# A change to a kernel

A Trainium2 kernel in raw Bass. Each change is traced through the code before it is run; then its result is given, and at the end why.

## The inputs

From the reference program:

~~~python
D_MODEL = 1024
BATCH = 1
SEQ = 512
DEPTH = 1
D_MIX = D_MODEL
M_HEADS = 4
M_DH = D_MODEL // 8
M_WIDTH = M_HEADS * M_DH
CONV_W = 4
CHUNK = 64
A_HEADS = 8
A_DH = D_MODEL // 16
A_WIDTH = A_HEADS * A_DH
IDX_HEADS = 8
IDX_DH = 64
TOPK_MAX = 256
Q_BLOCK = 128
P_HEADS = 8
N_KEYS = 128
N_EXPERTS = N_KEYS * N_KEYS
P_DK = 128
P_TOPK = 16
P_TOK_BLOCK = 128
EPS = 1e-6
_COL_SIZES = (M_WIDTH, M_WIDTH, M_WIDTH, M_WIDTH, M_HEADS, M_HEADS,
              A_WIDTH, A_DH, A_DH, IDX_HEADS * IDX_DH, IDX_DH, IDX_HEADS)
D_IN = 4 * M_WIDTH + 2 * M_HEADS + A_WIDTH + 2 * A_DH + IDX_HEADS * IDX_DH + IDX_DH + IDX_HEADS
F_GATE_OFFSET = 4 * M_WIDTH + M_HEADS
kernel_name = "hymba_mlstm_dsa_peer_block"
_drawn_inputs = setup_inputs
def setup_inputs(seed: int = 0) -> dict:
    key = jax.random.key(seed)
    ks = jax.random.split(key, 20)
    f32 = jnp.float32
    D = D_MODEL
    nrm = lambda k, s: jax.random.normal(k, s, f32)
    x = nrm(ks[0], (BATCH, SEQ, D))
    c = nrm(ks[1], (BATCH, D))
    w_ada = nrm(ks[2], (DEPTH, D, 6 * D)) * (0.5 * D ** -0.5)
    b_ada = nrm(ks[3], (DEPTH, 6 * D)) * 0.02
    norm1_g = 1.0 + 0.02 * nrm(ks[4], (DEPTH, D))
    w_in = nrm(ks[5], (DEPTH, D, D_IN)) * D ** -0.5
    f_bias = jnp.linspace(3.0, 6.0, M_HEADS, dtype=f32)
    b_in = (0.02 * nrm(ks[6], (DEPTH, D_IN))).at[:, F_GATE_OFFSET:F_GATE_OFFSET + M_HEADS].add(f_bias)
    conv_qk = nrm(ks[7], (DEPTH, CONV_W, 2 * M_WIDTH)) * CONV_W ** -0.5
    out_norm_m = 1.0 + 0.02 * nrm(ks[8], (DEPTH, M_WIDTH))
    out_norm_a = 1.0 + 0.02 * nrm(ks[9], (DEPTH, A_WIDTH))
    w_out = nrm(ks[10], (DEPTH, D_MIX, D)) * D_MIX ** -0.5
    norm2_g = 1.0 + 0.02 * nrm(ks[11], (DEPTH, D))
    w_peer_q = nrm(ks[12], (DEPTH, D, P_HEADS * P_DK)) * D ** -0.5
    peer_sub_keys = nrm(ks[13], (DEPTH, P_HEADS, 2, N_KEYS, P_DK // 2)) * (P_DK // 2) ** -0.5
    peer_u = nrm(ks[14], (DEPTH, N_EXPERTS, D)) * D ** -0.5
    peer_v = nrm(ks[15], (DEPTH, N_EXPERTS, D)) * P_HEADS ** -0.5
    final_g = 1.0 + 0.02 * nrm(ks[16], (D,))
    return {"x": x, "c": c, "w_ada": w_ada, "b_ada": b_ada, "norm1_g": norm1_g,
            "w_in": w_in, "b_in": b_in, "conv_qk": conv_qk, "out_norm_m": out_norm_m,
            "out_norm_a": out_norm_a, "w_out": w_out, "norm2_g": norm2_g,
            "w_peer_q": w_peer_q, "peer_sub_keys": peer_sub_keys, "peer_u": peer_u,
            "peer_v": peer_v, "final_g": final_g}
def setup_inputs(seed=0):
    import zlib
    import numpy as np
    out = dict(_drawn_inputs(seed))
    spreads = {}
    factors = {'norm1_g': 4.634,
     'out_norm_m': 79.053,
     'out_norm_a': 49.317,
     'norm2_g': 25.204,
     'final_g': 26.175}
    for name, (base, spread) in spreads.items():
        noise = np.random.default_rng([zlib.crc32(name.encode()), seed]).standard_normal(out[name].shape)
        drawn = base * np.exp(spread * noise) if base else spread * noise
        out[name] = __import__('jax').numpy.asarray(drawn.astype(out[name].dtype))
    for name, factor in factors.items():
        out[name] = (out[name] * factor).astype(out[name].dtype)
    return out
~~~

## The kernel

This version passes the check below. Parts that the changes do not touch are left out, as marked.

~~~python
import concourse.bass as bass
from concourse import mybir
from contextlib import ExitStack
D = 1024
T = 512
P = 128
KB = D // P
NT = T // P
CONV_W = 4
M_HEADS, M_DH = 4, 128
A_HEADS, A_DH = 8, 64
IDX_HEADS = 8
N_SEL = 128
P_HEADS, N_KEYS, P_TOPK = 8, 128, 16
EPS = 1e-6
Z_IQ, Z_IK, Z_MISC, Z_MQ, Z_MK, Z_AQ, Z_AK, Z_MV, Z_MO = 0, 4, 5, 6, 10, 14, 18, 19, 23
Z_TILES = 27
Z_HEAD = 6
ADA_HEAD, ADA_CHUNKS = 8, 24
MISC_MI, MISC_IW, MISC_MF, MISC_AV = 0, 8, 32, 64
C_C, C_BADA, C_N1, C_BIN, C_CONV = 0, 8, 56, 64, 91
C_OUTN, C_N2, C_FG, C_END = 123, 131, 139, 147
GROUPS = 4
GI = N_KEYS // GROUPS
UNIT = 512
RAW_SLOTS, SPLIT_SLOTS = 4, 2
ZU, OU, QU, EU = 2 * Z_TILES, 2 * KB, 2 * KB, 2 * GI
UNITS = ZU + OU + QU + 2 * GROUPS * EU
GT = 8
NEG, TAKEN = -1e30, -3e30
def stream_order():
    order = [("z", 0, ZU), ("o", 0, OU), ("q", 0, QU), ("u", 0, EU), ("u", 1, EU)]
    for g in range(GROUPS - 2):
        order += [("v", g, EU), ("u", g + 2, EU)]
    order += [("v", GROUPS - 2, EU), ("v", GROUPS - 1, EU)]
    first, at = {}, 0
    for name, g, n in order:
        first[name, g] = at
        at += n
    return order, first
class Steps:
    def __init__(self, eng, sem):
        self.eng, self.sem, self.n, self.turn, self.skipped = eng, sem, 0, None, 0
    def did(self, ins):
        ins.then_inc(self.sem, 1)
        self.n += 1
    def settle(self, back=0):
        n = self.n - back
        self.eng.wait_ge(self.sem, n if self.turn is None else self.turn + (n - self.skipped))
    def do(self, ins):
        self.did(ins)
        self.settle()
    def loop(self, start, end, per):
        return _StepLoop(self, start, end, per)
class Rounds(Steps):
    def turn_over(self):
        self.settle()
        self.eng.sem_clear(self.sem)
        self.n = 0
class _StepLoop:
    def __init__(self, steps, start, end, per):
        self.s, self.start, self.end, self.per = steps, start, end, per
    def __enter__(self):
        self.ctx = self.s.eng.Fori(self.start, self.end)
        i = self.ctx.__enter__()
        self.before = self.s.n
        self.s.turn, self.s.skipped = i * self.per, self.start * self.per
        return i
    def __exit__(self, *error):
        assert error[0] or self.s.n - self.before == self.per, (self.s.n - self.before, self.per)
        self.s.turn = None
        self.s.n = self.before + self.per * (self.end - self.start)
        return self.ctx.__exit__(*error)
def build_layer(nc, x_t, cols_in, wada_in, stream_in, keys_in, out):
    fp32, fp32r, u32, bf16 = mybir.dt.float32, mybir.dt.float32r, mybir.dt.uint32, mybir.dt.bfloat16
    ALU, ACT, AX = mybir.AluOpType, mybir.ActivationFunctionType, mybir.AxisListType
    ds = bass.ds
    ORDER, FIRST = stream_order()
    x2_dram = nc.dram_tensor("x2_dram", [P, KB, T], fp32, kind="Internal").ap()
    part_dram = nc.dram_tensor("part_dram", [GROUPS - 1, KB, P, T], fp32, kind="Internal").ap()
    BASE = 16512
    def at(name, shape, offset, dt=fp32):
        size = 2 if dt == bf16 else 4
        for n in shape[1:]:
            size *= n
        assert BASE + offset + size <= 229344, (name, offset, size)
        return nc.alloc_sbuf_tensor_at(name, shape, dt, offset=BASE + offset)
# ... lines 88 to 109 left out
    iota = at("iota", [P, N_KEYS], C0 + 864)
    ones = at("ones", [P, P], C0 + 1376)
    ident = at("ident", [P, P], C0 + 1888)
    silu_c = at("silu_c", [P, KB], C0 + 2400)
    key_rep = at("key_rep", [P, N_KEYS, GT], C0 + 2432, bf16)
    def fa(name, shape, offset, dt=fp32):
        return at(name, shape, 4 * offset, dt)
    def fb(name, shape, offset, dt=fp32):
        return at(name, shape, B0 + 4 * offset, dt)
    x = fa("x", [P, KB, T], 0)
    z = fa("z", [P, Z_TILES, T], 4096)
    ada_w0 = fa("ada_w0", [P, ADA_HEAD, KB, 256], 16384)
    ada_w = fa("ada_w", [P, 3, KB, 256], 17920)
    qk = fa("qk", [P, 2 * M_HEADS, T], 24064)
    mask = fa("mask", [P, 1280], 28160)
    score = fa("score", [P, 1152], 29440)
    misc_t = fa("misc_t", [P, NT, P], 30592)
    relu = fa("relu", [P, 2, T], 31104)
    emm = fa("emm", [P, NT, M_HEADS], 32128)
    wcol = fa("wcol", [P, NT, M_HEADS], 32144)
    den = fa("den", [P, NT, M_HEADS], 32160)
    hrs = fa("hrs", [P, NT, M_HEADS], 32176)
    best8 = fb("best8", [P, 3 * 8], 6144)
    s_max = fa("s_max", [P, 2], 32200)
    s_sum = fa("s_sum", [P, 2], 32208)
    s_neg = fa("s_neg", [P, 2], 32216)
    o_rs = fa("o_rs", [P, A_HEADS], 32224)
    v_aug = fa("v_aug", [P, NT, M_HEADS, M_DH + 1], 17920)
    num = fa("num", [P, NT, M_HEADS, M_DH + 1], 17920 + 2064)
    decay = fa("decay", [P, 1280], 17920 + 4128)
    hm = fa("hm", [P, NT, M_HEADS, M_DH], 4096 + T * Z_MQ)
    hm2 = fa("hm2", [P, NT, M_HEADS, M_DH], 4096 + T * Z_MK)
    h_tmp = fa("h_tmp", [P, KB, T], 4096)
    rstd = fa("rstd", [P, T], 4096 + T * KB)
    sq = fa("sq", [P, KB, T], 4096 + T * (KB + 1))
    prob = fb("prob", [P, 2, T], 0)
    prob_t = fb("prob_t", [P, 2, NT, P], 1024)
    att = fb("att", [P, A_HEADS, A_DH], 2048)
    att2 = fb("att2", [P, A_HEADS, A_DH], 2560)
    rows = fb("rows", [P, 5, T], 3072)
    R_LF, R_B, R_W, R_MX, R_M = range(5)
    sel = fb("sel", [P, M_HEADS, P], 5632)
    q_t = fa("q_t", [P, P_HEADS, T], 4096)
    s12 = fa("s12", [P, NT * P_HEADS, 2, N_KEYS], 16384)
# ... lines 154 to 168 left out
    bank = [nc.alloc_psum_tensor(f"bank{i}", [P, 512], fp32) for i in range(8)]
    ctx = ExitStack()
    with ctx:
        names = {}
        def S(name):
            if name not in names:
                names[name] = ctx.enter_context(nc.semaphore(name))
            return names[name]
        raw_ready = [S(f"raw_ready{i}") for i in range(RAW_SLOTS)]
        block = ctx.enter_context(nc.Block())
        tile_bank = bank[0:2]
        gate_bank = bank[2:4]
        sum_bank = bank[4:8]
        V_TR = Z_MV + 3
        TILE0 = {("z", 0): 0, ("o", 0): Z_TILES, ("q", 0): Z_TILES + KB}
        for g in range(GROUPS):
            TILE0["u", g] = Z_TILES + 2 * KB + g * GI
        @block.sync
        def _(sp):
            sp.wait_ge(S("x_in"), 16)
            for c in range(ADA_HEAD):
                sp.dma_start(ada_w0[:, c, :, :], wada_in[c]).then_inc(S(f"ada_head{c}"), 16)
            for n in range(RAW_SLOTS):
                sp.dma_start(raw[:, n, :], stream_in[n]).then_inc(raw_ready[n], 16)
            def refill(n, slot):
                sp.wait_ge(S("w_split"), n - (RAW_SLOTS - 1))
                src = stream_in[n] if isinstance(n, int) else stream_in[ds(n, 1), :, :].rearrange("a p f -> (a p) f")
                sp.dma_start(raw[:, slot, :], src).then_inc(raw_ready[slot], 16)
            def refills(first, end):
                turns = (end - first) // RAW_SLOTS
                if turns:
                    with sp.Fori(0, turns) as i:
                        for s in range(RAW_SLOTS):
                            refill(i * RAW_SLOTS + (first + s), (first + s) % RAW_SLOTS)
                for n in range(first + turns * RAW_SLOTS, end):
                    refill(n, n % RAW_SLOTS)
# ... lines 205 to 225 left out
            refills(at + 4 * KB, UNITS)
        def coef_lows(eng, own, subtract, g, other=None, halfway=(), beside=None):
            first, buf = FIRST["v", g], (g % 2) * GI
            def clow(k, s, i1):
                eng.wait_ge(S(f"c_high{g}"), k + 1)
                src = coef[:, i1, :] if isinstance(i1, int) else coef[:, ds(i1, 1), :]
                subtract(c_lo[:, s % SPLIT_SLOTS, :], src, c_hi[:, s % SPLIT_SLOTS, :].bitcast(fp32), ALU.subtract
                         ).then_inc(S(f"c_split{g}"), 1)
# ... lines 234 to 257 left out
        def _(pool):
# ... lines 259 to 271 left out
            def norm_low(n):
                for k in range(KB):
                    pool.wait_ge(S("h_high"), KB * n + k + 1)
                    pool.tensor_tensor(hs_lo[:, k, :], h_tmp[:, k, :], hs_hi[:, k, :].bitcast(fp32), ALU.subtract
                                       ).then_inc(S("h_low"), 1)
            def low(n, slot):
                pool.wait_ge(S("w_high"), n + 1)
                pool.tensor_tensor(w_lo[:, slot % SPLIT_SLOTS, :], raw[:, slot % RAW_SLOTS, :],
                                   w_hi[:, slot % SPLIT_SLOTS, :].bitcast(fp32), ALU.subtract).then_inc(S("w_split"), 1)
            def lows(first, count):
                with pool.Fori(0, count // 4) as i:
                    for u in range(4):
                        low(i * 4 + (first + u), first + u)
                for n in range(first + count // 4 * 4, first + count):
                    low(n, n)
# ... lines 287 to 308 left out
            for g in range(GROUPS):
# ... lines 310 to 312 left out
                elif g < GROUPS - 1:
                    lows(first + 2, EU)
                else:
                    lows(first + 2, EU - 4)
                    low(UNITS - 2, UNITS - 2)
# ... lines 318 to 321 left out
        def _(act):
            own = Steps(act, S("act_own"))
            A = act.activation
            act.dma_start(cols[:, :], cols_in).then_inc(S("cols_in"), 16)
            act.dma_start(x[:, :, :], x_t).then_inc(S("x_in"), 16)
            def ada_load(c):
                act.wait_ge(S("ada_used"), max(c - 2, ADA_HEAD))
                act.dma_start(ada_w[:, c % 3, :, :], wada_in[c]).then_inc(S(f"ada_in{c % 3}"), 16)
            act.wait_ge(S("cols_in"), 16)
            A(silu_c[:, :], cols[:, C_C:C_C + KB], ACT.Silu).then_inc(S("c_silu"), 1)
            act.wait_ge(S("x_in"), 16)
            for k in range(KB):
                A(sq[:, k, :], x[:, k, :], ACT.Square).then_inc(S("x_sq"), 1)
            act.sem_inc(S("tile_out"), 2)
            def high_at(i, slot, free=True):
                if free:
                    act.wait_ge(S("unit_done"), i * 4 + (slot - 1) if i is not None else slot - 1)
                full = 16 * (slot // RAW_SLOTS + 1)
                act.wait_ge(raw_ready[slot % RAW_SLOTS], i * 16 + full if i is not None else full)
                A(w_hi[:, slot % SPLIT_SLOTS, :], raw[:, slot % RAW_SLOTS, :], ACT.Copy).then_inc(S("w_high"), 1)
            def norm_high(n):
                act.wait_ge(S("mean_ready"), n + 1)
                A(rstd[:, :], rstd[:, :], ACT.Sqrt).then_inc(S("root_ready"), 1)
                for k in range(KB):
                    act.wait_ge(S("h_ready"), KB * n + k + 1)
                    A(hs_hi[:, k, :], h_tmp[:, k, :], ACT.Copy).then_inc(S("h_high"), 1)
            norm_high(0)
            high_at(None, 0, False)
            high_at(None, 1, False)
            def z_out(t, bankno):
                act.wait_ge(S("unit_done"), t * 2 + 2)
                dst = z[:, t, :] if isinstance(t, int) else z[:, ds(t, 1), :]
                b = cols[:, C_BIN + t:C_BIN + t + 1] if isinstance(t, int) else cols[:, ds(t + C_BIN, 1)]
                A(dst, tile_bank[bankno][:, :], ACT.Identity, bias=b).then_inc(S("tile_out"), 1)
            act.wait_ge(S("h_low"), KB)
            for c in range(ADA_HEAD, ADA_HEAD + 3):
                ada_load(c)
            with act.Fori(0, Z_HEAD // 2) as i:
                for j in range(2):
                    high_at(i, 2 * j + 2)
                    high_at(i, 2 * j + 3)
                    z_out(i * 2 + j, j)
            idx_tiles = [t for t in range(1, NT) for h in range(IDX_HEADS)]
            for t in range(Z_HEAD, Z_TILES):
                high_at(None, 2 * t + 2)
                high_at(None, 2 * t + 3)
                z_out(t, t % 2)
                if t == Z_HEAD:
                    act.wait_ge(S("misc_tr"), 1)
                    A(misc_t[:, :, :], bank[3][:, :].rearrange("p (t c) -> p t c", t=NT), ACT.Copy
                      ).then_inc(S("misc_ready"), 1)
                for n in range(4 * (t - Z_HEAD - 1), 4 * (t - Z_HEAD)):
                    if 0 <= n < len(idx_tiles):
                        w = (idx_tiles[n] + 1) * P
                        act.wait_ge(S("idx_dot"), n + 1)
                        if n >= 2:
                            act.wait_ge(S("idx_added"), n - 1)
                        A(relu[:, n % 2, 0:w], bank[4 + n % 4][:, 0:w], ACT.Relu).then_inc(S("idx_relu"), 1)
                if Z_HEAD < t <= Z_HEAD + ADA_CHUNKS - ADA_HEAD - 3:
                    ada_load(ADA_HEAD + 2 + t - Z_HEAD)
                if t == Z_MQ + 7:
                    f_row = z[32:36, Z_MISC, :]
                    own.do(A(rows[32:36, 0, :], f_row, ACT.Abs))
                    own.do(A(rows[32:36, 1, :], rows[32:36, 0, :], ACT.Exp, scale=-1.0))
                    A(rows[32:36, 2, :], rows[32:36, 1, :], ACT.Ln, bias=1.0).then_inc(S("soft_f"), 1)
                h = t - V_TR
                if 0 <= h < M_HEADS:
                    act.wait_ge(S("ada_used"), ADA_CHUNKS)
                    act.wait_ge(S("v_tr"), h + 1)
                    A(v_aug[:, :, h, 0:M_DH], bank[4 + h][:, :].rearrange("p (j d) -> p j d", j=NT),
                      ACT.Copy).then_inc(S("v_ready"), 1)
            act.wait_ge(S("tile_out"), Z_TILES + 2)
            for t in range(2 * M_HEADS):
                act.wait_ge(S("conv"), t + 1)
# ... lines 396 to 404 left out
            for h in range(M_HEADS):
                act.wait_ge(S("decay_arg"), h + 1)
                A(decay[:, :], decay[:, :], ACT.Exp).then_inc(S("decay_exp"), 1)
            act.wait_ge(S("hm_mean"), 1)
            A(hrs[:, :, :], hrs[:, :, :], ACT.Sqrt).then_inc(S("hm_root"), 1)
# ... lines 410 to 430 left out
            def highs(first, count):
                with act.Fori(0, count // 4) as i:
                    for u in range(4):
                        high_at(i, first + u)
# ... lines 435 to 440 left out
            def q_tiles():
                with act.Fori(0, KB // 2) as i:
                    for j in range(2):
                        u = ZU + OU + 2 + 2 * j
                        high_at(i, u)
                        high_at(i, u + 1)
                        t = i * 2 + j
                        act.wait_ge(S("unit_done"), t * 2 + (FIRST["q", 0] + 2))
                        A(q_t[:, ds(t, 1), :], tile_bank[(TILE0["q", 0] + j) % 2][:, :], ACT.Copy
                          ).then_inc(S("tile_out"), 1)
            act.wait_ge(S("h_low"), 2 * KB)
            q_tiles()
            for k in range(NT * P_HEADS // 2):
# ... lines 454 to 457 left out
            def u_tiles(g, base=0, count=GI // 2):
                with act.Fori(0, count) as i:
                    for j in range(2):
                        u = FIRST["u", g] + 2 + 2 * j
                        high_at(i, u)
                        high_at(i, u + 1)
                        act.wait_ge(S("unit_done"), i * 4 + (u + 0))
                        A(coef[:, ds(i * 2 + ((g % 2) * GI + j), 1), :], tile_bank[(TILE0["u", g] + j) % 2][:, :],
                          ACT.Gelu).then_inc(S("tile_out"), 1)
            def soft_gates():
                for t in range(NT):
                    act.wait_ge(S("top_shift"), t + 1)
                    A(top[:, t * 8:(t + 1) * 8, :], top[:, t * 8:(t + 1) * 8, :], ACT.Exp).then_inc(S("top_exp"), 1)
                for k in range(3):
                    act.wait_ge(S("slot_tr"), k + 1)
                    dst = (slot_i1, slot_i2, slot_gf)[k]
                    A(dst[:, :], bank[4 + k][:, :], ACT.Copy).then_inc(S("slot_out"), 1)
# ... lines 475 to 477 left out
                def chigh(slot, i1):
                    src = coef[:, i1, :] if isinstance(i1, int) else coef[:, ds(i1, 1), :]
                    A(c_hi[:, slot % SPLIT_SLOTS, :], src, ACT.Copy).then_inc(S(f"c_high{g}"), 1)
# ... lines 481 to 517 left out
        def _(dve):
            own = Steps(dve, S("dve_own"))
            rnd = Rounds(dve, S("dve_round"))
            V = nc.vector
            dve.sem_inc(S("gated"), 2)
            def mean(n, src_bank, rstd=rstd):
                dve.wait_ge(S("sq_sum"), n + 1)
                V.tensor_scalar(rstd[:, :], src_bank[:, :], 1.0 / D, EPS, ALU.mult, ALU.add
                                ).then_inc(S("mean_ready"), 1)
                dve.wait_ge(S("root_ready"), n + 1)
                own.do(V.reciprocal(rstd[:, :], rstd[:, :]))
            def scaled(n):
                for k in range(KB):
                    own.did(V.tensor_tensor(h_tmp[:, k, :], x[:, k, :], rstd[:, :], ALU.mult))
                own.settle()
            def normed(amp, shift):
                for k in range(KB):
                    V.tensor_scalar(h_tmp[:, k, :], h_tmp[:, k, :], amp[:, k:k + 1], ada[:, shift + k:shift + k + 1],
                                    ALU.mult, ALU.add).then_inc(S("h_ready"), 1)
            mean(0, bank[3])
            dve.wait_ge(S("x_in"), 16)
            scaled(0)
            dve.wait_ge(S("cols_in"), 16)
            dve.wait_ge(S("ada_used"), ADA_HEAD)
            own.do(V.tensor_tensor(ada[:, 0:16], bank[2][:, 0:16], cols[:, C_BADA:C_BADA + 16], ALU.add))
            own.do(V.scalar_tensor_tensor(out=amp1[:, :], in0=ada[:, 8:16], scalar=1.0, in1=cols[:, C_N1:C_N1 + 8],
                                          op0=ALU.add, op1=ALU.mult))
            normed(amp1, 0)
            dve.wait_ge(S("consts"), 1)
            dve.wait_ge(S("mask0"), 1)
            def conv_tile(c):
                dve.wait_ge(S("tile_out"), Z_MQ + c + 3)
                src, dst = z[:, Z_MQ + c, :], qk[:, c, :]
                tap = lambda j: cols[:, C_CONV + 4 * c + j:C_CONV + 4 * c + j + 1]
                own.do(V.tensor_scalar(dst, src, tap(CONV_W - 1), None, ALU.mult))
                for back in range(1, CONV_W):
                    ins = V.scalar_tensor_tensor(out=dst[:, back:T], in0=src[:, 0:T - back],
                                                 scalar=tap(CONV_W - 1 - back), in1=dst[:, back:T],
                                                 op0=ALU.mult, op1=ALU.add)
                    if back < CONV_W - 1:
                        own.do(ins)
                ins.then_inc(S("conv"), 1)
            def weights(t, h):
                return misc_t[:, t, MISC_IW + h:MISC_IW + h + 1]
            n, at_score = 0, 0
            for t in range(1, NT):
                w = (t + 1) * P
                dst = score[:, at_score:at_score + w]
                for h in range(IDX_HEADS):
                    dve.wait_ge(S("idx_relu"), n + 1)
                    if h == 0:
                        dve.wait_ge(S("misc_ready"), 1)
                        ins = V.tensor_scalar(dst, relu[:, n % 2, 0:w], weights(t, h), None, ALU.mult)
                    else:
                        dve.wait_ge(S("idx_added"), n)
                        ins = V.scalar_tensor_tensor(out=dst, in0=relu[:, n % 2, 0:w], scalar=weights(t, h), in1=dst,
                                                     op0=ALU.mult, op1=ALU.add)
                    ins.then_inc(S("idx_added"), 1)
                    n += 1
                    if n % 4 == 0:
                        conv_tile(n // 4 - 1)
                dve.wait_ge(S("idx_added"), n)
                own.do(V.tensor_scalar(dst, dst, 64.0 ** -0.5 * IDX_HEADS ** -0.5, None, ALU.mult))
                own.did(V.tensor_tensor(dst[:, t * P:w], dst[:, t * P:w], mask[:, 0:P], ALU.add))
                at_score += w
            own.settle()
            spans, at_score = [], 0
            for t in range(1, NT):
                spans.append(slice(at_score, at_score + (t + 1) * P))
                at_score += (t + 1) * P
            with dve.Fori(0, N_SEL // 8):
                for k, span in enumerate(spans):
                    rnd.did(V.max(best8[:, 8 * k:8 * k + 8], score[:, span]))
                for k, span in enumerate(spans):
                    rnd.settle(len(spans) - 1)
                    rnd.did(V.match_replace(score[:, span], best8[:, 8 * k:8 * k + 8], score[:, span], TAKEN))
                rnd.turn_over()
            V.tensor_scalar(mask[:, P:P + at_score], score[:, 0:at_score], (NEG + TAKEN) / 2, NEG, ALU.is_gt, ALU.mult
                            ).then_inc(S("mask_ready"), 1)
            for c in range(len(spans) * IDX_HEADS // 4, 2 * M_HEADS):
                conv_tile(c)
            dve.wait_ge(S("soft_f"), 1)
            R = lambda k: rows[0:4, k, :]
            own.do(V.scalar_tensor_tensor(out=R(R_LF), in0=z[32:36, Z_MISC, :], scalar=0.0, in1=rows[32:36, 2, :],
                                          op0=ALU.min, op1=ALU.subtract))
            own.do(V.memset(R(R_W), 1.0))
            own.do(V.tensor_tensor_scan(out=R(R_B), data0=R(R_W), data1=R(R_LF), initial=0.0, op0=ALU.mult, op1=ALU.add))
            own.do(V.tensor_tensor(R(R_W), z[0:4, Z_MISC, :], R(R_B), ALU.subtract))
            own.do(V.tensor_tensor_scan(out=R(R_MX), data0=R(R_W), data1=R(R_W), initial=0.0, op0=ALU.max, op1=ALU.max))
            V.tensor_tensor(R(R_M), R(R_B), R(R_MX), ALU.add).then_inc(S("rows_ready"), 1)
            dve.wait_ge(S("ada_used"), 24)
            V.tensor_tensor(ada[:, 16:48], bank[2][:, 16:48], cols[:, C_BADA + 16:C_BADA + 48], ALU.add
                            ).then_inc(S("ada_ready"), 1)
            dve.wait_ge(S("ada_ready"), 1)
            own.do(V.scalar_tensor_tensor(out=amp2[:, :], in0=ada[:, 32:40], scalar=1.0, in1=cols[:, C_N2:C_N2 + 8],
                                          op0=ALU.add, op1=ALU.mult))
            dve.wait_ge(S("ada_used"), 24)
            V.memset(v_aug[:, :, :, M_DH:M_DH + 1], 1.0).then_inc(S("v_ones"), 1)
            n = 0
            for h in range(M_HEADS):
                dve.wait_ge(S("neg_m"), h + 1)
                if h == 0:
                    dve.wait_ge(S("wcol_ready"), 1)
                else:
                    dve.wait_ge(S("num_half"), 2 * h)
                off = 0
                for j in range(NT):
                    w = (NT - j) * P
                    ins = V.tensor_scalar(decay[:, off:off + w], bank[2][:, j * P:T], wcol[:, j, h:h + 1], 0.0,
                                          ALU.add, ALU.min)
                    off += w
                ins.then_inc(S("decay_arg"), 1)
# ... lines 630 to 653 left out
            own.do(V.reduce_sum(hrs[:, :, :], hm2[:, :, :, :], AX.X))
            V.tensor_scalar(hrs[:, :, :], hrs[:, :, :], 1.0 / M_DH, EPS, ALU.mult, ALU.add).then_inc(S("hm_mean"), 1)
            dve.wait_ge(S("hm_root"), 1)
            own.do(V.reciprocal(hrs[:, :, :], hrs[:, :, :]))
            V.tensor_tensor(hm[:, :, :, :], hm[:, :, :, :], bc(hrs[:, :, :], M_DH), ALU.mult).then_inc(S("hm_ready"), 1)
            dve.wait_ge(S("mo_gate"), M_HEADS)
            for h in range(M_HEADS):
# ... lines 661 to 666 left out
            for t in range(NT):
# ... lines 668 to 678 left out
                    def finish(m, head):
                        dve.wait_ge(S("o_dot"), m + 1)
                        own.do(V.reciprocal(s_sum[:, m % 2:m % 2 + 1], s_sum[:, m % 2:m % 2 + 1]))
                        V.tensor_scalar(att[:, head, :], bank[2 + m % 2][:, 0:A_DH], s_sum[:, m % 2:m % 2 + 1], None,
                                        ALU.mult).then_inc(S("o_out"), 1)
# ... lines 684 to 689 left out
                own.do(V.reduce_sum(o_rs[:, :], att2[:, :, :], AX.X))
                V.tensor_scalar(o_rs[:, :], o_rs[:, :], 1.0 / A_DH, EPS, ALU.mult, ALU.add).then_inc(S("att_mean"), 1)
                dve.wait_ge(S("att_root"), t + 1)
                own.do(V.reciprocal(o_rs[:, :], o_rs[:, :]))
                V.tensor_tensor(att[:, :, :], att[:, :, :], o_rs[:, :].unsqueeze(2).broadcast_to([P, A_HEADS, A_DH]),
                                ALU.mult).then_inc(S("att_ready"), 1)
                dve.wait_ge(S("att_tr"), t + 1)
                V.tensor_tensor(z[:, Z_IQ:Z_IQ + 4, t * P:(t + 1) * P],
                                bank[2][:, :].rearrange("p (f q) -> p f q", f=4),
                                cols[:, C_OUTN + 4:C_OUTN + 8].unsqueeze(2).broadcast_to([P, 4, P]), ALU.mult
                                ).then_inc(S("cat_a"), 1)
                at_mask += w
            for k in range(KB):
                dve.wait_ge(S("unit_done"), FIRST["o", 0] + 2 * k + 2)
                V.scalar_tensor_tensor(out=x[:, k, :], in0=tile_bank[(TILE0["o", 0] + k) % 2][:, :],
                                       scalar=ada[:, 16 + k:17 + k], in1=x[:, k, :], op0=ALU.mult, op1=ALU.add
                                       ).then_inc(S("tile_out"), 1)
            dve.wait_ge(S("tile_out"), TILE0["o", 0] + KB + 2)
            mean(1, bank[3])
            scaled(1)
            normed(amp2, 24)
            dve.wait_ge(S("s_ready"), NT * P_HEADS // 2)
            H = P_HEADS
            for t in range(NT):
                sl = slice(t * H, (t + 1) * H)
                for h in range(H):
                    b = lambda a, k: best[:, t * H + h, a, 8 * k:8 * k + 8]
                    bi = lambda a, k: best_iu[:, t * H + h, a, 8 * k:8 * k + 8]
                    for k in range(2):
                        for a in range(2):
                            own.did(V.max(b(a, k), s12[:, t * H + h, a, :]))
                        for a in range(2):
                            own.settle(1)
                            own.did(V.max_index(bi(a, k), b(a, k), s12[:, t * H + h, a, :]))
                        if k == 0:
                            for a in range(2):
                                own.settle(1)
                                own.did(V.match_replace(s12[:, t * H + h, a, :], b(a, 0), s12[:, t * H + h, a, :], TAKEN))
                            own.settle()
# ... lines 729 to 774 left out
            def one_hots(g, i, par):
                if g or not isinstance(i, int):
                    dve.wait_ge(S("rows_used"), i + (g * (T // GT) - 1))
                keys_of = lambda table, n: table[:, ds(i * GT, GT)].unsqueeze(1).broadcast_to([P, n, GT])
                own.did(V.tensor_tensor(eq1[:, par, :, :], key_rep[:, g * GI:(g + 1) * GI, :], keys_of(slot_i1, GI),
                                        ALU.is_equal))
                V.tensor_tensor(rows2[:, par, :, :], key_rep[:, :, :], keys_of(slot_i2, N_KEYS), ALU.is_equal
                                ).then_inc(S("rows2_ready"), 1)
                own.settle()
                V.tensor_tensor(rows1[:, par, :, :, :], eq1[:, par, :, :].unsqueeze(1).broadcast_to([P, 3, GI, GT]),
                                slot_g[:, :, ds(i * GT, GT)].unsqueeze(2).broadcast_to([P, 3, GI, GT]), ALU.mult
                                ).then_inc(S("rows1_ready"), 1)
            def apply_gates(g, i, par):
                buf = (g % 2) * GI
                dve.wait_ge(S("rows_used"), i + (g * (T // GT) + 1))
                c = coef[:, buf:buf + GI, ds(i * GT, GT)]
                V.tensor_tensor(c, c, gate_bank[par][:, 0:GT * GI].rearrange("p (n e) -> p e n", n=GT), ALU.mult
                                ).then_inc(S("gated"), 1)
# ... lines 793 to 810 left out
            def sums_out(g, half, ds_=range(4)):
                dve.wait_ge(S("unit_done"), FIRST["v", g] + (half + 1) * GI)
                for d in ds_:
                    k = half * 4 + d
                    if g < GROUPS - 1:
                        if half:
                            dve.wait_ge(S(f"part_saved{d}"), 16 * (2 * g + 1))
                        V.tensor_copy(y_stage[g][:, d, :], sum_bank[d][:, :]).then_inc(S("y_out"), 1)
                    else:
                        V.scalar_tensor_tensor(out=part[:, 3, k, :], in0=sum_bank[d][:, :],
                                               scalar=ada[:, 40 + k:41 + k], in1=part[:, 3, k, :],
                                               op0=ALU.mult, op1=ALU.add).then_inc(S("sums_added"), 1)
            def v_phase(g):
                coef_lows(dve, own, V.tensor_tensor, g, None, (lambda: sums_out(g, 0, range(1)),
                                                          lambda: sums_out(g, 0, range(1, 4))))
                sums_out(g, 1)
# ... lines 827 to 845 left out
            def first_half_out():
                dve.wait_ge(S("x2_back"), 16 * KB)
                sums_out(GROUPS - 1, 0, range(1))
            def rest_out():
                sums_out(GROUPS - 1, 0, range(1, 4))
                dve.wait_ge(S("part_back"), 16 * KB * (GROUPS - 1))
                dve.wait_ge(S("sums_added"), 4)
            coef_lows(dve, own, V.tensor_tensor, GROUPS - 1, None, (first_half_out, rest_out), add_earlier)
            own.settle()
            sums_out(GROUPS - 1, 1)
            dve.wait_ge(S("sums_added"), KB)
            mean(2, bank[3], rstd_end)
            for k in range(KB):
                V.scalar_tensor_tensor(out=part[:, 2, k, :], in0=part[:, 3, k, :], scalar=cols[:, C_FG + k:C_FG + k + 1],
                                       in1=rstd_end[:, :], op0=ALU.mult, op1=ALU.mult).then_inc(S("out_ready"), 1)
        @block.tensor
        def _(pe):
            mm = nc.tensor.matmul
            def square_sums(n, sq=sq):
                for k in range(KB):
                    pe.wait_ge(S("x_sq"), KB * n + k + 1)
                    ins = mm(bank[3][:, :], ones[:, :], sq[:, k, :], start=(k == 0), stop=(k == KB - 1))
                ins.then_inc(S("sq_sum"), 1)
            def ada_chunk(c):
                if c < ADA_HEAD:
                    pe.wait_ge(S(f"ada_head{c}"), 16)
                    w = ada_w0[:, c, :, :]
                else:
                    done = c // 3 - (ADA_HEAD + (c - ADA_HEAD) % 3) // 3 + 1
                    pe.wait_ge(S(f"ada_in{c % 3}"), 16 * done)
                    w = ada_w[:, c % 3, :, :]
                for j in range(2):
                    for k in range(KB):
                        ins = mm(bank[2][:, 2 * c + j:2 * c + j + 1], w[:, k, j * P:(j + 1) * P],
                                 silu_c[:, k:k + 1], start=(k == 0), stop=(k == KB - 1))
                ins.then_inc(S("ada_used"), 1)
            def split_unit(u, out_of, start, stop, inputs=None):
                s = u % SPLIT_SLOTS
                half = 4 * (not start)
                for k in range(4):
                    if inputs:
                        pe.wait_ge(S(inputs[0]), inputs[1] + half + k + 1)
                    wh = w_hi[:, s, k * P:(k + 1) * P]
                    mm(out_of, wh, hs_hi[:, half + k, :], start=(start and k == 0), stop=False)
                    mm(out_of, wh, hs_lo[:, half + k, :], start=False, stop=False)
                    ins = mm(out_of, w_lo[:, s, k * P:(k + 1) * P], hs_hi[:, half + k, :], start=False,
                             stop=(stop and k == 3))
                return ins
            def tile(phase, i, j, extra=None, inputs=None):
                u0, t0 = FIRST[phase] + 2 * j, TILE0[phase] + j
                dst = tile_bank[t0 % 2][:, :]
                pe.wait_ge(S("tile_out"), i * 2 + (t0 + 1))
                for h in range(2):
                    pe.wait_ge(S("w_split"), i * 4 + (u0 + h + 1))
                    split_unit(u0 + h, dst, h == 0, h == 1, inputs).then_inc(S("unit_done"), 1)
                    if extra:
                        extra(i, 2 * j + h)
            def tiles(phase, count, extra=None, inputs=None):
                if inputs:
                    for j in range(2):
                        tile(phase, 0, j, extra, inputs if j == 0 else None)
                with pe.Fori(1 if inputs else 0, count // 2) as i:
                    for j in range(2):
                        tile(phase, i, j, extra)
            def transposes(dst, sources):
                for n, src in enumerate(sources):
                    w = src.shape[0]
                    ins = nc.tensor.transpose(dst[:, n * w:(n + 1) * w], src, ident[0:w, 0:w])
                return ins
            pe.wait_ge(S("consts"), 1)
            square_sums(0)
            pe.wait_ge(S("c_silu"), 1)
            for c in range(ADA_HEAD):
                ada_chunk(c)
            idx = [(t, h) for t in range(1, NT) for h in range(IDX_HEADS)]
            def index_product(n):
                t, h = idx[n]
                if n >= 4:
                    pe.wait_ge(S("idx_relu"), n - 3)
                r = slice(64 * (h % 2), 64 * (h % 2) + 64)
                mm(bank[4 + n % 4][:, 0:(t + 1) * P], z[r, Z_IQ + h // 2, t * P:(t + 1) * P],
                   z[r, Z_IK, 0:(t + 1) * P], start=True, stop=True).then_inc(S("idx_dot"), 1)
            def beside(i, unit):
                u = unit - 2 * Z_HEAD
                if u == 1:
                    pe.wait_ge(S("tile_out"), Z_HEAD + 2)
                    transposes(bank[3], [z[:, Z_MISC, t * P:(t + 1) * P] for t in range(NT)]).then_inc(S("misc_tr"), 1)
                for n in (2 * u - 4, 2 * u - 3):
                    if 0 <= n < len(idx):
                        index_product(n)
                if u >= 3 and u % 2 and u < 3 + 2 * (ADA_CHUNKS - ADA_HEAD):
                    ada_chunk(ADA_HEAD + (u - 3) // 2)
                h = unit // 2 - V_TR
                if unit % 2 and 0 <= h < M_HEADS:
                    pe.wait_ge(S("idx_relu"), len(idx))
                    pe.wait_ge(S("tile_out"), Z_MV + h + 3)
                    transposes(bank[4 + h], [z[:, Z_MV + h, t * P:(t + 1) * P] for t in range(NT)]
                               ).then_inc(S("v_tr"), 1)
            tiles(("z", 0), Z_HEAD, inputs=("h_low", 0))
            for t in range(Z_HEAD, Z_TILES):
                tile(("z", 0), 0, t, beside)
            pe.wait_ge(S("v_ready"), M_HEADS)
            pe.wait_ge(S("rows_ready"), 1)
            pe.wait_ge(S("misc_ready"), 1)
            for k, row in enumerate((R_W, R_M)):
                for j in range(NT):
                    c = 16 * k + 4 * j
# ... lines 953 to 959 left out
            for h in range(M_HEADS):
                if h:
                    pe.wait_ge(S("decay_arg"), h)
                mm(bank[2][:, :], sel[0:4, h, :], rows[0:4, R_MX, :], start=True, stop=True).then_inc(S("neg_m"), 1)
                for j in range(NT):
                    if n >= 2:
                        pe.wait_ge(S("decayed"), n - 1)
                    mm(bank[4 + n % 2][:, 0:(NT - j) * P], qk[:, M_HEADS + h, j * P:(j + 1) * P], qk[:, h, j * P:T],
                       start=True, stop=True).then_inc(S("qk_dot"), 1)
                    n += 1
                pe.wait_ge(S("decayed"), n)
# ... lines 971 to 988 left out
            def scores(n):
                t, h = divmod(n, A_HEADS)
                if n >= 2:
                    pe.wait_ge(S("s_masked"), n - 1)
                r = slice(64 * (h % 2), 64 * (h % 2) + 64)
                mm(bank[4 + n % 2][:, 0:(t + 1) * P], z[r, Z_AQ + h // 2, t * P:(t + 1) * P],
                   z[r, Z_AK, 0:(t + 1) * P], start=True, stop=True).then_inc(S("s_dot"), 1)
            heads = NT * A_HEADS
            pe.wait_ge(S("emm_ready"), 1)
# ... lines 998 to 1033 left out
            def gates(g, q, par):
                pe.wait_ge(S("gated"), q + (g * (T // GT) + 1))
                pe.wait_ge(S("rows1_ready"), q + (g * (T // GT) + 1))
                pe.wait_ge(S("rows2_ready"), q + (g * (T // GT) + 1))
                for n in range(GT):
                    dst = gate_bank[par][:, n * GI:(n + 1) * GI]
                    for k in range(3):
                        ins = mm(dst, rows2[:, par, :, n], rows1[:, par, k, :, n], start=(k == 0), stop=(k == 2))
                ins.then_inc(S("rows_used"), 1)
            def v_units(g, with_gates):
                first = FIRST["v", g]
                for half in range(2):
                    f = first + half * GI
                    def unit(i, u, start, stop):
                        s = (f + u) % SPLIT_SLOTS
                        pe.wait_ge(S("w_split"), i * 4 + (f + u + 1))
# ... lines 1050 to 1083 left out
_INS = ["x_t", "cols", "wada", "stream", "keys"]
def lay_out(inputs):
    import numpy as np
    a = {k: np.asarray(v) for k, v in inputs.items()}
# ... lines 1088 to 1117 left out
    def units(w):
        n = w.shape[1] // P
        return w.reshape(2, 4, P, n, P).transpose(3, 0, 2, 1, 4).reshape(2 * n, P, UNIT)
# ... lines 1121 to 1137 left out
def kernel(**inputs):
# ... lines 1139 to 1144 left out
    for name in _INS:
        arr = np.ascontiguousarray(laid[name])
        arrays[f"in_{name}"] = arr
        args.append(nc.dram_tensor(f"in_{name}", arr.shape, mybir.dt.float32, kind="ExternalInput").ap())
    out = nc.dram_tensor("out_t", [P, KB, T], mybir.dt.float32, kind="ExternalOutput").ap()
# ... lines 1150 to 1153 left out
~~~

## The check

Each version is built for the chip and then run in the instruction-level simulator with its race detector on. The run must end, and the outputs must be finite and agree with the reference within bounds. A version can fail by a data race, a semaphore race, a deadlock, NaN or inf, wrong values, a read of memory that it has not written, or a refusal by the build. The simulator fills memory that was never written with NaN and refuses most reads of bytes that still belong to an earlier tile.

## Change 1, to the kernel above

~~~diff
--- before.py
+++ after.py
@@ -123,20 +123,21 @@
     qk = fa("qk", [P, 2 * M_HEADS, T], 24064)
     mask = fa("mask", [P, 1280], 28160)
     score = fa("score", [P, 1152], 29440)
-    misc_t = fa("misc_t", [P, NT, P], 30592)
-    relu = fa("relu", [P, 2, T], 31104)
+    relu = fa("relu", [P, 2, T], 30592)
+    misc_t = fa("misc_t", [P, NT, P], 31616)
     emm = fa("emm", [P, NT, M_HEADS], 32128)
     wcol = fa("wcol", [P, NT, M_HEADS], 32144)
     den = fa("den", [P, NT, M_HEADS], 32160)
     hrs = fa("hrs", [P, NT, M_HEADS], 32176)
+    ada_acc = fb("ada_acc", [P, 2, 256], 6200)
     best8 = fb("best8", [P, 3 * 8], 6144)
     s_max = fa("s_max", [P, 2], 32200)
     s_sum = fa("s_sum", [P, 2], 32208)
     s_neg = fa("s_neg", [P, 2], 32216)
     o_rs = fa("o_rs", [P, A_HEADS], 32224)
-    v_aug = fa("v_aug", [P, NT, M_HEADS, M_DH + 1], 17920)
-    num = fa("num", [P, NT, M_HEADS, M_DH + 1], 17920 + 2064)
-    decay = fa("decay", [P, 1280], 17920 + 4128)
+    v_aug = fa("v_aug", [P, NT, M_HEADS, M_DH + 1], 4096 + T * Z_IQ)
+    decay = fa("decay", [P, 1280], 29440)
+    num = fb("num", [P, NT, M_HEADS, M_DH + 1], 0)
     hm = fa("hm", [P, NT, M_HEADS, M_DH], 4096 + T * Z_MQ)
     hm2 = fa("hm2", [P, NT, M_HEADS, M_DH], 4096 + T * Z_MK)
     h_tmp = fa("h_tmp", [P, KB, T], 4096)
@@ -179,6 +180,7 @@
         tile_bank = bank[0:2]
         gate_bank = bank[2:4]
         sum_bank = bank[4:8]
+        ADA_BESIDE = list(range(1, 7)) + list(range(8, 14)) + list(range(Z_TILES - 4, Z_TILES))
         V_TR = Z_MV + 3
         TILE0 = {("z", 0): 0, ("o", 0): Z_TILES, ("q", 0): Z_TILES + KB}
         for g in range(GROUPS):
@@ -325,7 +327,7 @@
             act.dma_start(cols[:, :], cols_in).then_inc(S("cols_in"), 16)
             act.dma_start(x[:, :, :], x_t).then_inc(S("x_in"), 16)
             def ada_load(c):
-                act.wait_ge(S("ada_used"), max(c - 2, ADA_HEAD))
+                act.wait_ge(S("ada_summed"), max(c - 2, ADA_HEAD))
                 act.dma_start(ada_w[:, c % 3, :, :], wada_in[c]).then_inc(S(f"ada_in{c % 3}"), 16)
             act.wait_ge(S("cols_in"), 16)
             A(silu_c[:, :], cols[:, C_C:C_C + KB], ACT.Silu).then_inc(S("c_silu"), 1)
@@ -356,13 +358,8 @@
             act.wait_ge(S("h_low"), KB)
             for c in range(ADA_HEAD, ADA_HEAD + 3):
                 ada_load(c)
-            with act.Fori(0, Z_HEAD // 2) as i:
-                for j in range(2):
-                    high_at(i, 2 * j + 2)
-                    high_at(i, 2 * j + 3)
-                    z_out(i * 2 + j, j)
             idx_tiles = [t for t in range(1, NT) for h in range(IDX_HEADS)]
-            for t in range(Z_HEAD, Z_TILES):
+            for t in range(Z_TILES):
                 high_at(None, 2 * t + 2)
                 high_at(None, 2 * t + 3)
                 z_out(t, t % 2)
@@ -377,8 +374,8 @@
                         if n >= 2:
                             act.wait_ge(S("idx_added"), n - 1)
                         A(relu[:, n % 2, 0:w], bank[4 + n % 4][:, 0:w], ACT.Relu).then_inc(S("idx_relu"), 1)
-                if Z_HEAD < t <= Z_HEAD + ADA_CHUNKS - ADA_HEAD - 3:
-                    ada_load(ADA_HEAD + 2 + t - Z_HEAD)
+                if t in ADA_BESIDE[:-3]:
+                    ada_load(ADA_HEAD + 3 + ADA_BESIDE.index(t))
                 if t == Z_MQ + 7:
                     f_row = z[32:36, Z_MISC, :]
                     own.do(A(rows[32:36, 0, :], f_row, ACT.Abs))
@@ -386,7 +383,6 @@
                     A(rows[32:36, 2, :], rows[32:36, 1, :], ACT.Ln, bias=1.0).then_inc(S("soft_f"), 1)
                 h = t - V_TR
                 if 0 <= h < M_HEADS:
-                    act.wait_ge(S("ada_used"), ADA_CHUNKS)
                     act.wait_ge(S("v_tr"), h + 1)
                     A(v_aug[:, :, h, 0:M_DH], bank[4 + h][:, :].rearrange("p (j d) -> p j d", j=NT),
                       ACT.Copy).then_inc(S("v_ready"), 1)
@@ -526,7 +522,7 @@
                                 ).then_inc(S("mean_ready"), 1)
                 dve.wait_ge(S("root_ready"), n + 1)
                 own.do(V.reciprocal(rstd[:, :], rstd[:, :]))
-            def scaled(n):
+            def scaled():
                 for k in range(KB):
                     own.did(V.tensor_tensor(h_tmp[:, k, :], x[:, k, :], rstd[:, :], ALU.mult))
                 own.settle()
@@ -534,9 +530,39 @@
                 for k in range(KB):
                     V.tensor_scalar(h_tmp[:, k, :], h_tmp[:, k, :], amp[:, k:k + 1], ada[:, shift + k:shift + k + 1],
                                     ALU.mult, ALU.add).then_inc(S("h_ready"), 1)
-            mean(0, bank[3])
-            dve.wait_ge(S("x_in"), 16)
-            scaled(0)
+            def ada_sums(chunks):
+                srcs = []
+                for c in chunks:
+                    if c < ADA_HEAD:
+                        dve.wait_ge(S(f"ada_head{c}"), 16)
+                        srcs.append(ada_w0[:, c, :, :])
+                    else:
+                        loads = c // 3 - (ADA_HEAD + (c - ADA_HEAD) % 3) // 3 + 1
+                        dve.wait_ge(S(f"ada_in{c % 3}"), 16 * loads)
+                        srcs.append(ada_w[:, c % 3, :, :])
+                    if c >= 2:
+                        dve.wait_ge(S("ada_used"), c - 1)
+                for k in range(KB):
+                    for c, w in zip(chunks, srcs):
+                        acc = ada_acc[:, c % 2, :]
+                        if k == 0:
+                            ins = V.tensor_scalar(acc, w[:, k, :], silu_c[:, k:k + 1], None, ALU.mult)
+                        else:
+                            own.settle(0 if k == KB - 1 and c == chunks[-1] else len(chunks) - 1)
+                            ins = V.scalar_tensor_tensor(out=acc, in0=w[:, k, :], scalar=silu_c[:, k:k + 1], in1=acc,
+                                                         op0=ALU.mult, op1=ALU.add)
+                        if k < KB - 1:
+                            own.did(ins)
+                        else:
+                            ins.then_inc(S("ada_summed"), 1)
+            dve.wait_ge(S("c_silu"), 1)
+            dve.wait_ge(S("cols_in"), 16)
+            for c in range(0, ADA_HEAD, 2):
+                ada_sums((c, c + 1))
+                if c == 2:
+                    mean(0, bank[3])
+                    dve.wait_ge(S("x_in"), 16)
+                    scaled()
             dve.wait_ge(S("cols_in"), 16)
             dve.wait_ge(S("ada_used"), ADA_HEAD)
             own.do(V.tensor_tensor(ada[:, 0:16], bank[2][:, 0:16], cols[:, C_BADA:C_BADA + 16], ALU.add))
@@ -545,6 +571,8 @@
             normed(amp1, 0)
             dve.wait_ge(S("consts"), 1)
             dve.wait_ge(S("mask0"), 1)
+            for c in range(ADA_HEAD, ADA_HEAD + 6):
+                ada_sums((c,))
             def conv_tile(c):
                 dve.wait_ge(S("tile_out"), Z_MQ + c + 3)
                 src, dst = z[:, Z_MQ + c, :], qk[:, c, :]
@@ -576,6 +604,7 @@
                     n += 1
                     if n % 4 == 0:
                         conv_tile(n // 4 - 1)
+                        ada_sums((ADA_HEAD + 5 + n // 4,))
                 dve.wait_ge(S("idx_added"), n)
                 own.do(V.tensor_scalar(dst, dst, 64.0 ** -0.5 * IDX_HEADS ** -0.5, None, ALU.mult))
                 own.did(V.tensor_tensor(dst[:, t * P:w], dst[:, t * P:w], mask[:, 0:P], ALU.add))
@@ -596,6 +625,8 @@
                             ).then_inc(S("mask_ready"), 1)
             for c in range(len(spans) * IDX_HEADS // 4, 2 * M_HEADS):
                 conv_tile(c)
+            for c in range(ADA_CHUNKS - 4, ADA_CHUNKS):
+                ada_sums((c,))
             dve.wait_ge(S("soft_f"), 1)
             R = lambda k: rows[0:4, k, :]
             own.do(V.scalar_tensor_tensor(out=R(R_LF), in0=z[32:36, Z_MISC, :], scalar=0.0, in1=rows[32:36, 2, :],
@@ -605,13 +636,13 @@
             own.do(V.tensor_tensor(R(R_W), z[0:4, Z_MISC, :], R(R_B), ALU.subtract))
             own.do(V.tensor_tensor_scan(out=R(R_MX), data0=R(R_W), data1=R(R_W), initial=0.0, op0=ALU.max, op1=ALU.max))
             V.tensor_tensor(R(R_M), R(R_B), R(R_MX), ALU.add).then_inc(S("rows_ready"), 1)
-            dve.wait_ge(S("ada_used"), 24)
+            dve.wait_ge(S("ada_used"), ADA_CHUNKS)
             V.tensor_tensor(ada[:, 16:48], bank[2][:, 16:48], cols[:, C_BADA + 16:C_BADA + 48], ALU.add
                             ).then_inc(S("ada_ready"), 1)
             dve.wait_ge(S("ada_ready"), 1)
             own.do(V.scalar_tensor_tensor(out=amp2[:, :], in0=ada[:, 32:40], scalar=1.0, in1=cols[:, C_N2:C_N2 + 8],
                                           op0=ALU.add, op1=ALU.mult))
-            dve.wait_ge(S("ada_used"), 24)
+            dve.wait_ge(S("idx_dot"), len(spans) * IDX_HEADS)
             V.memset(v_aug[:, :, :, M_DH:M_DH + 1], 1.0).then_inc(S("v_ones"), 1)
             n = 0
             for h in range(M_HEADS):
@@ -706,7 +737,7 @@
                                        ).then_inc(S("tile_out"), 1)
             dve.wait_ge(S("tile_out"), TILE0["o", 0] + KB + 2)
             mean(1, bank[3])
-            scaled(1)
+            scaled()
             normed(amp2, 24)
             dve.wait_ge(S("s_ready"), NT * P_HEADS // 2)
             H = P_HEADS
@@ -867,17 +898,10 @@
                     ins = mm(bank[3][:, :], ones[:, :], sq[:, k, :], start=(k == 0), stop=(k == KB - 1))
                 ins.then_inc(S("sq_sum"), 1)
             def ada_chunk(c):
-                if c < ADA_HEAD:
-                    pe.wait_ge(S(f"ada_head{c}"), 16)
-                    w = ada_w0[:, c, :, :]
-                else:
-                    done = c // 3 - (ADA_HEAD + (c - ADA_HEAD) % 3) // 3 + 1
-                    pe.wait_ge(S(f"ada_in{c % 3}"), 16 * done)
-                    w = ada_w[:, c % 3, :, :]
+                pe.wait_ge(S("ada_summed"), c + 1)
                 for j in range(2):
-                    for k in range(KB):
-                        ins = mm(bank[2][:, 2 * c + j:2 * c + j + 1], w[:, k, j * P:(j + 1) * P],
-                                 silu_c[:, k:k + 1], start=(k == 0), stop=(k == KB - 1))
+                    ins = mm(bank[2][:, 2 * c + j:2 * c + j + 1], ada_acc[:, c % 2, j * P:(j + 1) * P], ones[:, 0:1],
+                             start=True, stop=True)
                 ins.then_inc(S("ada_used"), 1)
             def split_unit(u, out_of, start, stop, inputs=None):
                 s = u % SPLIT_SLOTS
@@ -913,9 +937,11 @@
                     ins = nc.tensor.transpose(dst[:, n * w:(n + 1) * w], src, ident[0:w, 0:w])
                 return ins
             pe.wait_ge(S("consts"), 1)
-            square_sums(0)
-            pe.wait_ge(S("c_silu"), 1)
-            for c in range(ADA_HEAD):
+            for c in range(4):
+                ada_chunk(c)
+                if c == 1:
+                    square_sums(0)
+            for c in range(4, ADA_HEAD):
                 ada_chunk(c)
             idx = [(t, h) for t in range(1, NT) for h in range(IDX_HEADS)]
             def index_product(n):
@@ -933,17 +959,16 @@
                 for n in (2 * u - 4, 2 * u - 3):
                     if 0 <= n < len(idx):
                         index_product(n)
-                if u >= 3 and u % 2 and u < 3 + 2 * (ADA_CHUNKS - ADA_HEAD):
-                    ada_chunk(ADA_HEAD + (u - 3) // 2)
+                if unit % 2 and unit // 2 in ADA_BESIDE:
+                    ada_chunk(ADA_HEAD + ADA_BESIDE.index(unit // 2))
                 h = unit // 2 - V_TR
                 if unit % 2 and 0 <= h < M_HEADS:
                     pe.wait_ge(S("idx_relu"), len(idx))
                     pe.wait_ge(S("tile_out"), Z_MV + h + 3)
                     transposes(bank[4 + h], [z[:, Z_MV + h, t * P:(t + 1) * P] for t in range(NT)]
                                ).then_inc(S("v_tr"), 1)
-            tiles(("z", 0), Z_HEAD, inputs=("h_low", 0))
-            for t in range(Z_HEAD, Z_TILES):
-                tile(("z", 0), 0, t, beside)
+            for t in range(Z_TILES):
+                tile(("z", 0), 0, t, beside, ("h_low", 0) if t == 0 else None)
             pe.wait_ge(S("v_ready"), M_HEADS)
             pe.wait_ge(S("rows_ready"), 1)
             pe.wait_ge(S("misc_ready"), 1)
~~~

### Trace

1. Hunks in order.
   - Layout: `relu` moves to words 30592..31616 and `misc_t` to 31616..32128. `ada_acc` is new at fb 6200..6712. `v_aug` goes to 4096..6160, `decay` to 29440..30720, `num` to fb 0..2064.
   - `ADA_BESIDE` = 1..6, 8..13, 23..26 (16 entries).
   - ACT: `ada_load` waits `ada_summed`; the z head is unrolled; loads follow `ADA_BESIDE[:-3]`; the `ada_used` wait before the `v_aug` copy is gone.
   - DVE: `scaled()` loses its argument; `ada_sums` is added at the start, after `mask0`, in the index loop and after the convs; the `v_ones` wait becomes `idx_dot`.
   - PE: `ada_chunk` becomes two matmuls on `ada_acc`; `square_sums(0)` sits after chunk 1; all z tiles are unrolled with `beside`.

2. Arithmetic. Old: column 2c+j = sum over k and p of w[p,k,jP+m]·silu[p,k]. New: DVE forms acc[p,:] = sum over k, then `mm(..., ada_acc[:, c % 2, j * P:(j + 1) * P], ones[:, 0:1])` sums over p. The output is [128,1], as before. Each is a single fp32 matmul with start and stop, so clearing the bank's written bits harms no open group. The value is the same.

3. Does the interleaved chain wait for its own predecessor? Pair (0,1): a0 gives n=1, b0 gives n=2. At k=1, `settle(1)` waits 1 (a0), a1 makes 3, and the next `settle(1)` waits 2 (b0). At k=7, n=14: a waits 13 (a6). a7 goes to `ada_summed`, so n stays 14, and b's `settle(0)` waits 14 (b6). Singles use back 0. Each read-after-write on DVE has a semaphore, which the Trainium skill's VectorE page requires.

4. Reuse of `ada_acc`. Chunk c waits `ada_used` >= c-1, so chunk c-2 has been read by PE. PE waits `ada_summed` >= c+1. Both engines complete in order. The WAR and RAW are both ordered.

5. Start-up order. PE does chunks 0 and 1, square sums, then 2 and 3. DVE sums (0,1), then (2,3) needing `ada_used` 1 and 2, then `mean(0)` needing `sq_sum`, which PE issues without anything from pair (2,3). Pair (4,5) needs 3 and 4, and (6,7) needs 5 and 6. No cycle. The DVE read of `bank[2][:, 0:16]` waits 8, and PE's chunk 8 needs `ada_summed` 9, which comes after that read, so there is no bank collision.

6. Load slots. c=8,9,10 go to slots 2,0,1 after `ada_summed` >= 8, when every byte of `ada_w0` has been consumed by DVE. For c>=11 the wait is c-2, so chunk c-3 (same slot) is summed. The load count for c=11 is 3-2+1=2, correct. Thirteen loads cover 11..23. PE no longer reads `ada_w`, so `ada_summed` is sufficient.

7. Can the z phase deadlock? Early part: ACT t=1 loads 11 after sum 8. At t=3, load 13 needs sum 10, which needs `ada_used` 9; chunk 8 is at the end of t=1. At t=6, load 16 needs sum 13, which needs `ada_used` 12; chunk 11 is at t=4. These close.

8. Middle: at t=8, load 17 needs `ada_summed` 15, that is chunk 14, summed after `conv_tile(0)`. That conv waits `tile_out` >= 6+0+3 = 9, so tiles 0..6 out; ACT has already passed z_out(8). It also needs four relus, issued at t=7, and `ada_used` 13 (chunk 12 at t=5). PE's own chunk 14 at t=8 follows index products 6 and 7 in `beside`, so ACT's relus at t=8 are not starved. PE's chunk 15 at t=9 needs sum 15 after relu 8, emitted at ACT t=8. Sum 15 needs chunk 13 (t=6). This closes too.

9. End: sum 19 after n=24 needs relu 24 (t=12), load 19 (t=10) and chunk 17 (t=11). PE chunk 19 is at t=13, and load 22 at t=13 needs sum 19. Load 23 at t=23 needs sum 20, which follows the top-k and conv 7 (tile 13) and `ada_used` 19 from t=12. Sum 22 needs chunk 20 (t=23) and sum 23 needs chunk 21 (t=24). PE chunk 23 at t=26 then proceeds. Every wait is met by earlier work.

10. Unrolled head. With i absent, `high_at(None, 2)` waits `unit_done` 1 and raw 16; slot 4 waits 3 and 32: the same values as the loop. For t<6, u is negative, so `beside` emits no index products or transposes. `h_low` is passed at t=0 only, as `tiles` did.

11. `v_aug` over z tiles 0..3 and 16 words of tile 4. Readers are the 24 index matmuls. ACT's copy waits `v_tr`, before which PE waits `idx_relu` >= 24, hence all dots are done. The DVE memset of the ones column waits `idx_dot` >= 24 directly. `cat_a` rewrites tiles 0..3 only after `att_tr`, from PE's in-order attention part after the mLSTM matmuls. Is every `v_aug` byte written? ACT writes columns 0..127 per head and DVE column 128.

12. `decay` over `score` and the first 128 words of `relu`. The last readers are DVE's mask op and index accumulations, earlier on DVE and followed by many semaphore waits on later DVE work. The relu writer, ACT, is already waited for through `idx_relu`. `mask` ends at 29440 exactly, and moved `misc_t` ends at 32128, where `emm` starts. No printed overlap remains live.

13. `num` over `prob`, `prob_t` and 16 words of `att`. By the printed layout those are attention buffers, and the printed score and finish chain passes through DVE's `s_masked`, after its `hm` work. The exact `num` accesses are in omitted lines. `rows` starts at 3072 and `sel` at 5632, so they stay clear.

14. `ada_acc` at fb 6200 clears `best8`, which ends at 6168. B0, C0 and the buffers of the omitted layout lines are not printed, so an overlap above 6200 cannot be tested. PSUM: DVE's `bank[2][:, 16:48]` read waits `ADA_CHUNKS`, unchanged in value. Operands are SBUF fp32 with a [P,1] scalar, both tensors starting at partition 0; legal on VectorE.

15. Weighing: no fault appears in printed code. The riskiest new access is ACT's `v_aug` write over index queries, closed by `pe.wait_ge(S("idx_relu"), len(idx))` before `v_tr`. The tight wait chain of load 17 is closed by conv 0 needing only tile 6. What remains is the unseen layout around `ada_acc` and `num`. The forecast is a pass.

Verdict before the run: it passes the check (chance of passing: 83 in 100).

### Result

The version passed the check.

## Why change 1 passed

A near version failed with a data race:

~~~text
RaceCondition: Single-core race (core 0)
READ(ada_acc_87) without proper synchronization with prior op WRITE(ada_acc_87) which is DVE instruction #14, but this READ is only synchronized with DVE instructions through #13.
[cut]
~~~

From that version to this one:

~~~diff
--- before.py
+++ after.py
@@ -549,5 +549,5 @@
                             ins = V.tensor_scalar(acc, w[:, k, :], silu_c[:, k:k + 1], None, ALU.mult)
                         else:
-                            own.settle(len(chunks) - 1)
+                            own.settle(0 if k == KB - 1 and c == chunks[-1] else len(chunks) - 1)
                             ins = V.scalar_tensor_tensor(out=acc, in0=w[:, k, :], scalar=silu_c[:, k:k + 1], in1=acc,
                                                          op0=ALU.mult, op1=ALU.add)
~~~

The easiest break is the two-chunk chain in `ada_sums`. For a pair, writes alternate a, b. Each step but the last counts on `dve_own`, so after k = 6 `own.n` is 14, with a6 as 13 and b6 as 14. At k = 7, a7 needs 13, and `settle(1)` gives it. But a7 goes to `ada_summed`, not `own.did`, so n stays 14.

The near version's `own.settle(len(chunks) - 1)` again waits only for 13 before b7, whose `in1=acc` was written by b6. The message says exactly this: the `ada_acc` read is synchronized through #13, while the prior write is #14. The pair is likely b6 and b7 of chunks (0, 1), since the message names only the writer's number. `own.settle(0 if k == KB - 1 and c == chunks[-1] else len(chunks) - 1)` waits for 14. A single chunk already had back 0.

The deciding rule, that a same-engine read-after-write on DVE needs a wait or an explicit drain, rests on the message and the Trainium skill's VectorE page. That page also reports that one intervening DVE op removed the stale read in its measurement. Here a7 stands between b6 and b7, so the near version's effect on a chip is open (not run).

The remaining orders hold by `ada_used` >= c - 1 for reuse and `ada_summed` >= c + 1 for PE.

The trace in hindsight. Step 3 decided it: it recounted a6 as 13 and b6 as 14, noted that a7 leaves n at 14, and closed b7 by `settle(0)`, the exact line the near version lacks. Step 13 rested on left-out lines for `num`, and step 14 left the unprinted layout above fb 6200 open; the pass shows no clash there that the check detects. The load and wait chain of steps 7 to 9 ran without deadlock. Step 15 ranked the `v_aug` write as riskiest, while the near run points to the pair's last step.

To carry over. When interleaved accumulation chains wait at a fixed distance behind a counter, recount the last round by hand: an instruction that increments another semaphore instead does not advance the counter, so the next chain's wait falls one short.
